# A change to a kernel

A Trainium2 kernel in Tile. Each change is traced through the code before it is run; then its result is given, and at the end why.

## The inputs

From the reference program:

~~~python
D_MODEL = 1024
BATCH = 1
SEQ = 512
DEPTH = 2
MEM_LEN = 256
HEAD_DIM = 64
N_SB_HEADS = 8
N_FOX_HEADS = 8
N_MEM_HEADS = 4
MEM_HEAD_DIM = 128
SB_W = N_SB_HEADS * HEAD_DIM
FOX_W = N_FOX_HEADS * HEAD_DIM
MEM_W = N_MEM_HEADS * MEM_HEAD_DIM
N_BRANCH = 3
IN_W = 3 * SB_W + 3 * FOX_W + N_FOX_HEADS + MEM_W
D_FF = ((8 * D_MODEL // 3 + 127) // 128) * 128
Q_BLOCK = 128
RMS_EPS = 1e-6
kernel_name = 'hybrid_sb_fox_mem_macaron'
_drawn_inputs = setup_inputs
def setup_inputs(seed: int = 0) -> dict:
    key = jax.random.key(seed)
    ks = jax.random.split(key, 32)
    L = DEPTH
    def w(k, shape, fan_in):
        return jax.random.normal(k, shape, jnp.float32) * (fan_in ** -0.5)
    def gain(k, shape):
        return 1.0 + 0.05 * jax.random.normal(k, shape, jnp.float32)
    return {
        'x': jax.random.normal(ks[0], (BATCH, SEQ, D_MODEL), jnp.float32),
        'mem': jax.random.normal(ks[1], (BATCH, MEM_LEN, D_MODEL), jnp.float32),
        'ffn1_pre_g': gain(ks[2], (L, D_MODEL)),
        'ffn1_post_g': gain(ks[3], (L, D_MODEL)),
        'ffn1_w_gate': w(ks[4], (L, D_MODEL, D_FF), D_MODEL),
        'ffn1_w_up': w(ks[5], (L, D_MODEL, D_FF), D_MODEL),
        'ffn1_w_down': w(ks[6], (L, D_FF, D_MODEL), D_FF),
        'mix_pre_g': gain(ks[7], (L, D_MODEL)),
        'mix_post_g': gain(ks[8], (L, D_MODEL)),
        'w_in': w(ks[9], (L, D_MODEL, IN_W), D_MODEL),
        'b_forget': 2.0 + 0.5 * jax.random.normal(ks[10], (L, N_FOX_HEADS), jnp.float32),
        'mem_norm_g': gain(ks[11], (D_MODEL,)),
        'w_mem_kv': w(ks[12], (L, D_MODEL, 2 * MEM_W), D_MODEL),
        'w_gate': w(ks[13], (L, D_MODEL, N_BRANCH * D_MODEL), D_MODEL),
        'b_gate': 0.02 * jax.random.normal(ks[14], (L, N_BRANCH * D_MODEL), jnp.float32),
        'w_br_sb': w(ks[15], (L, SB_W, D_MODEL), SB_W),
        'w_br_fox': w(ks[16], (L, FOX_W, D_MODEL), FOX_W),
        'w_br_mem': w(ks[17], (L, MEM_W, D_MODEL), MEM_W),
        'w_out': w(ks[18], (L, D_MODEL, D_MODEL), D_MODEL),
        'ffn2_pre_g': gain(ks[19], (L, D_MODEL)),
        'ffn2_post_g': gain(ks[20], (L, D_MODEL)),
        'ffn2_w_gate': w(ks[21], (L, D_MODEL, D_FF), D_MODEL),
        'ffn2_w_up': w(ks[22], (L, D_MODEL, D_FF), D_MODEL),
        'ffn2_w_down': w(ks[23], (L, D_FF, D_MODEL), D_FF),
    }
def setup_inputs(seed=0):
    import zlib
    import numpy as np
    out = dict(_drawn_inputs(seed))
    spreads = {}
    factors = {'mem_norm_g': 5.854, 'b_gate': 7.169}
    for name, (base, spread) in spreads.items():
        noise = np.random.default_rng([zlib.crc32(name.encode()), seed]).standard_normal(out[name].shape)
        drawn = base * np.exp(spread * noise) if base else spread * noise
        out[name] = __import__('jax').numpy.asarray(drawn.astype(out[name].dtype))
    for name, factor in factors.items():
        out[name] = (out[name] * factor).astype(out[name].dtype)
    return out
~~~

## The kernel

This version passes the check below. Parts that the changes do not touch are left out, as marked.

~~~python
import itertools
from contextlib import nullcontext, ExitStack, contextmanager
import concourse.bass as bass
import concourse.tile as tile
from concourse import mybir
from concourse.masks import make_identity
from concourse._compat import with_exitstack
F32 = mybir.dt.float32
F32R = mybir.dt.float32r
BF16 = mybir.dt.bfloat16
U16 = mybir.dt.uint16
AF = mybir.ActivationFunctionType
ALU = mybir.AluOpType
AX = mybir.AxisListType
PSUM = bass.MemoryType.PSUM
P = 128
EPS = 1e-6
@with_exitstack
def kernel_body(
    ctx: ExitStack,
    tc: tile.TileContext,
    x: bass.AP,
# ... lines 23 to 46 left out
):
    nc = tc.nc
    _, S, D = x.shape
    M = mem.shape[1]
    L = w_in.shape[0]
    NT = S // P
    ND = D // P
    MT = M // P
    HD = 64
    NP = 4
    NH = 8
    HEAD_ROWS = ((slice(0, HD), slice(HD, P), 0), (slice(HD, P), slice(0, HD), 1))
    NMH = 4
    NF = 22
    FC = 8
    NC = 2
    TRI = (0, 512, 896, 1152)
    TRIW = 1280
    QLO = (0, 128, 256, 256)
    cst = ctx.enter_context(tc.tile_pool(name="cst", bufs=1))
    sb = ctx.enter_context(tc.tile_pool(name="sb", bufs=1))
    ps = ctx.enter_context(tc.tile_pool(name="ps", bufs=1, space=PSUM))
    nc.scalar.preload_act_table_set("natural_log_exp_and_others")
    ident = cst.tile([P, P], F32, name="ident")
    make_identity(nc, ident)
    ident16 = cst.tile([P, P], BF16, name="ident16")
    eps_t = cst.tile([P, 1], F32, name="eps_t")
    nc.vector.memset(eps_t[:], D * EPS)
    one_t = cst.tile([P, 1], F32, name="one_t")
    nc.vector.memset(one_t[:], 1.0)
    causal16 = cst.tile([P, P], BF16, name="causal16")
    sel = cst.tile([104, NH], F32, name="sel")
    def tmp(name):
        return sb.tile([P, S], F32, tag="f32t", bufs=10, name=name)
    BUFS = {"u": 2, "v": 6, "q": 2, "k": 2, "o": 8, "tri": 2, "raw": 2, "rs": 1, "cs": 1, "wh": 4, "wl": 4, "f": 4}
    def stile(shape, tag, name, dt=F32R):
        return sb.tile(shape, dt, tag=tag, bufs=BUFS[tag], name=name)
    def blk(tag, name):
        return stile([P, 2, S], tag, name)
    def pbank(tag, name):
        return ps.tile([P, S], F32, tag=tag, bufs=4, name=name)
    gain_srcs = (ffn1_pre_g, ffn1_post_g, mix_pre_g, mix_post_g, ffn2_pre_g, ffn2_post_g)
    memg = cst.tile([P, ND], F32, name="memg")
    nbgate = cst.tile([P, L, 3 * ND], F32, name="nbgate")
    bgate = cst.tile([P, L, 3 * ND], F32, name="bgate")
    bfor = cst.tile([NH, L], F32, name="bfor")
    def vectors():
        vecs, n = tmp("vecs"), L * 3 * ND
        nc.gpsimd.dma_start(vecs[0:ND, 0:P], mem_norm_g.rearrange("(d p) -> d p", p=P))
        nc.gpsimd.dma_start(vecs[0:n, P:2 * P], b_gate.rearrange("l (d p) -> (l d) p", p=P))
        yield 0.0
        pt = pbank("z", "vecs_t")
        nc.tensor.transpose(pt[:, 0:ND], vecs[0:ND, 0:P], ident[0:ND, 0:ND])
        nc.tensor.transpose(pt[:, P:P + n], vecs[0:n, P:2 * P], ident[0:n, 0:n])
        nc.scalar.copy(memg[:], pt[:, 0:ND])
        nc.scalar.copy(bgate[:].rearrange("p l d -> p (l d)"), pt[:, P:P + n])
        nc.scalar.mul(nbgate[:].rearrange("p l d -> p (l d)"), pt[:, P:P + n], -1.0)
        yield 0.2
    def gain_row(i, l, tag, name):
        t = stile([P, D], tag, name, F32)
        nc.sync.dma_start(t[:], gain_srcs[i][l:l + 1, :].broadcast_to([P, D]))
        return t
    def more_constants():
# ... lines 110 to 112 left out
        later(nc.vector.memset(t0[:, :P], 0.0))
        nc.gpsimd.affine_select(out=t0[:, 256:256 + P], in_=t0[:, :P], pattern=[[-1, P]], compare_op=ALU.is_ge,
                                fill=-1e30, base=0, channel_multiplier=1)
        t1 = tmp("c1")
# ... lines 117 to 121 left out
        with nc.allow_non_contiguous_dma(reason="small vectors"):
            nc.gpsimd.dma_start(bfor[:], b_forget.rearrange("l h -> h l"))
    @contextmanager
    def in_order(*engines):
# ... lines 126 to 131 left out
        for e in engines:
            prev = next((i for i in reversed(traced[:at]) if i.engine == e.engine), None)
            for i in traced[at:]:
                if i.engine == e.engine:
                    if prev is not None:
                        tc.add_manual_dep(i, prev.name, nosync, reason="in_order")
                    prev = i
    HALVES = (slice(0, S // 2), slice(S // 2, S))
    FULL = slice(0, S)
    def split(h_ap, l_ap, src, scale=None, later=False):
        if scale is None:
            both = [nc.scalar.copy(h_ap, src)]
            make = lambda: nc.vector.tensor_tensor(l_ap, src, h_ap.bitcast(F32), ALU.subtract)
        else:
            both = [nc.scalar.activation(h_ap, src, AF.Copy, scale=scale)]
            make = lambda: nc.vector.scalar_tensor_tensor(l_ap, src, scale, h_ap.bitcast(F32), ALU.mult, ALU.subtract)
        if later:
            return make
        both.append(make())
        if Q.pinned:
            for ins in both:
                tc.keep_in_program_order(ins)
        return both
    def functions(name):
        tc.keep_in_program_order(nc.scalar.preload_act_table_set(name))
    def sigmoid_neg(t, z, c, direct):
        if direct:
            nc.scalar.activation(t, z, AF.Sigmoid, scale=-1.0, bias=bgate[:, c[0], c[1]:c[1] + 1])
            return
        b, minus = nbgate[:, c[0], c[1]:c[1] + 1], bgate[:, c[0], c[1]:c[1] + 1]
        nc.scalar.activation(t, z, AF.Abs, bias=b)
        nc.scalar.activation(t, t, AF.Exp, scale=-1.0)
        nc.scalar.activation(t, t, AF.Ln, bias=one_t[:])
        nc.vector.scalar_tensor_tensor(t, z, minus, t, ALU.max, ALU.add)
        nc.scalar.activation(t, t, AF.Exp, scale=-1.0, bias=minus)
    def mm3(pt, lh, ll, rh, rl, start, stop, free=False):
        nc.tensor.matmul(pt, lh, rh, start=start, stop=False, skip_group_check=free)
        nc.tensor.matmul(pt, lh, rl, start=False, stop=False, skip_group_check=free)
        nc.tensor.matmul(pt, ll, rh, start=False, stop=stop, skip_group_check=free)
    def gemm(pt, units, m, act, ks=None):
        last = sum(un.nk for un in units) - 1
        for un in units:
            for k in range(un.nk):
                kk = un.k0 + k
                if ks is not None and kk not in ks:
                    continue
                c = slice(m * P, (m + 1) * P)
                ah, al = act(kk)
                mm3(pt, un.h[:, k, c], un.l[:, k, c], ah, al, kk == 0, kk == last)
                yield 3 * pt.shape[1] * PE_US
    def quad_act(ts):
        return lambda k, c=FULL: (ts[k // 4][:, k % 4, 0, c], ts[k // 4][:, k % 4, 1, c])
    def list_act(ts):
        return lambda k, c=FULL: (ts[k][:, 0, c], ts[k][:, 1, c])
    PE_US = 1 / 2370.0
    class Unit:
        def __init__(self, src, k0, nk, c0, ncol, name, scale=None):
            self.tags, self.place = ("wh", "wl"), "raw"
            self.src, self.k0, self.nk, self.c0, self.ncol, self.name, self.scale = src, k0, nk, c0, ncol, name, scale
            self.h = self.raw = None
        def waits(self):
            return self.raw is None and self.h is None
        def fetch(self):
            if not self.waits():
                return
            Q.took(self.place, 1)
            self.raw = stile([P, self.nk, self.ncol], self.place, "raw_" + self.name, F32)
            nc.sync.dma_start(self.raw[:], self.src[self.k0 * P:(self.k0 + self.nk) * P, self.c0:self.c0 + self.ncol]
                              .rearrange("(k p) c -> p k c", p=P))
        def load(self):
            if self.h is not None:
                return
            self.fetch()
            self.split_from(self.raw[:])
            self.loaded()
        def loaded(self):
            self.raw = None
            Q.took(self.place, -1)
            Q.fetch_ahead()
        def split_from(self, raw, **how):
            shape = [P, self.nk, self.ncol]
            if isinstance(self.tags, str):
                both = stile([P, 2] + shape[1:], self.tags, "w_" + self.name)
                self.h, self.l = both[:, 0], both[:, 1]
            else:
                self.h = stile(shape, self.tags[0], "wh_" + self.name)[:]
                self.l = stile(shape, self.tags[1], "wl_" + self.name)[:]
            return split(self.h, self.l, raw, scale=self.scale, **how)
    class BlockUnit(Unit):
        BLOCKS = ((0, 0), (1, 0), (0, 0), (1, 1), (1, 1), (0, 0), (1, 0))
        def __init__(self, n, src, rows, k0, nk, ncol, keep, name, place="raw"):
            super().__init__(src, k0, nk, 0, ncol, name)
            self.n, self.rows, self.keep, self.fetched, self.place = n, rows, keep, False, place
            self.heir, self.behind, self.cast = None, False, None
        def inherits(self, un):
            un.heir, self.place = self, None
        def waits(self):
            return not self.fetched
        def block(self, dst, b):
            r = (b[0] * self.rows + self.k0) * P
            return nc.sync.dma_start(dst, self.src[r:r + self.nk * P, b[1] * self.ncol:(b[1] + 1) * self.ncol]
                                     .rearrange("(k p) c -> p k c", p=P))
        def fetch(self):
            if self.fetched:
                return
            self.fetched = True
            if self.n == 2:
                tc.keep_in_program_order(self.block(self.keep.get(self.k0), (0, 1)))
            if self.place is None:
                return
            Q.took(self.place, 1)
            self.raw = stile([P, self.nk, self.ncol], self.place, "raw_" + self.name, F32)
            self.block(self.raw[:], self.BLOCKS[self.n])
        def loaded(self):
            if self.heir is None:
                super().loaded()
            else:
                self.heir.raw, self.heir.place, self.raw = self.raw, self.place, None
# ... lines 250 to 264 left out
        def __init__(self, make):
            self.make, self.got = make, {}
        def get(self, *key):
            if key not in self.got:
                self.got[key] = self.make(*key)
            return self.got[key]
    def wpair(src, ktiles, c0, name, scale=None):
        return [Unit(src, k, min(4, ktiles - k), c0, 256, f"{name}_{k}", scale) for k in range(0, ktiles, 4)]
    RINGS = {"raw": BUFS["raw"], "o": 0, "v": 0}
    class Queue:
        AHEAD = 4
        def __init__(self):
            self.jobs, self.at, self.gen, self.hold = [], 0, None, False
            self.chains, self.t = [], 0.0
            self.fetched = {place: 0 for place in RINGS}
            self.pinned = False
            self.since = 0.0
        def add(self, units, run, ready=None):
            self.jobs.append((units, run, ready))
            return len(self.jobs)
# ... lines 285 to 303 left out
        def load_ahead(self, n=AHEAD):
            ahead, i = 0, self.at + 1
            while i < len(self.jobs) and ahead < n:
                for un in self.jobs[i][0]:
                    un.load()
                    ahead += 1
                i += 1
            self.hold = False
        def load_next(self, n):
            for units, _, _ in self.jobs[self.at + 1:]:
                for un in units:
                    if un.h is None:
                        if n == 0:
                            return
                        un.load()
                        n -= 1
        def fetch_ahead(self):
            for units, _, _ in self.jobs[self.at:]:
                for un in units:
                    if un.waits():
                        if un.place in RINGS and self.fetched[un.place] >= RINGS[un.place]:
                            return
                        un.fetch()
        def took(self, place, n):
            if place in RINGS:
                self.fetched[place] += n
        def until(self, n):
            while self.at < n and self.step(n) is not None:
                pass
        def past(self, n, us_, limit):
            self.until(n)
            while self.at == n and self.since < us_ and self.step(limit) is not None:
                pass
        def spawn(self, chain):
            self.chains.append([self.t, chain])
# ... lines 339 to 359 left out
    Q = Queue()
    hT = []
    hsave = nc.dram_tensor("hsave", (NT, P, D), F32, kind="Internal").ap()
    gsave = [nc.dram_tensor(f"gsave{l}", (ND, P, S), F32, kind="Internal").ap() for l in range(L)]
    HF = (slice(0, S), slice(S, D))
    FULL_D = slice(0, D)
    def new_h(name):
        hT[:] = [stile([P, D], "o", f"h{name}_{t}", F32) for t in range(NT)]
    assert D == 32 * 32
    RS = -16.0
# ... lines 370 to 383 left out
    class Sub:
        def __init__(self, name, g_post, g_pre, half, tag, slack=0.0):
            self.slack = slack
            self.name, self.g_post, self.g_pre, self.half, self.tag = name, g_post, g_pre, half, tag
            self.done, self.us, self.held = set(), [], {}
        def ready(self, tiles):
            return lambda: self.done.issuperset(tiles)
        def begin(self):
            self.fs = [stile([P, D], "f", f"f{self.name}_{t}", F32) for t in range(NT)]
        def gains(self, quick=False):
# ... lines 394 to 407 left out
            self.sf, self.sh = ([sb.tile([P, 6], F32, tag="ns" + x, bufs=NT, name=f"n{x}{self.name}_{t}")
                                 for t in range(NT)] for x in "fh")
        def squared(self, src, st, a, junk):
            nc.scalar.activation(junk, src, AF.Square, accum_out=st[:, a:a + 1])
        def scaled(self, dst, src, hf):
            c = RS * (0.5 if self.half else 1.0)
            nc.vector.scalar_tensor_tensor(dst, src, c, self.gp[:, HF[hf]], ALU.mult, ALU.mult)
        def alloc(self):
            if not self.us:
                self.us = [stile([P, 4, 2, S], "u", f"us_{self.name}_{i}") for i in range(2)]
        def result(self, t, hf, src):
            sq = tmp(f"sq{self.name}_{t}_{hf}")
            self.squared(src, self.sf[t], hf, sq[:])
            scale = lambda: self.scaled(self.fs[t][:, HF[hf]], src, hf)
            if t in self.held:
                self.held[t] = scale
            else:
                self.held[t] = None
                scale()
        def residual(self, t):
            r = rstd(self.sf[t], 0, 1, self.held[t])
            f, h = self.fs[t], hT[t]
            if self.g_pre is None:
                for c in HF if t < NT - 1 else (HF[1], slice(0, S // 2), slice(S // 2, S)):
                    nc.vector.scalar_tensor_tensor(h[:, c], f[:, c], r, h[:, c], ALU.mult, ALU.add)
                    nc.sync.dma_start(out[0, t * P:(t + 1) * P, c], h[:, c])
            else:
                nc.vector.scalar_tensor_tensor(h[:], f[:], r, h[:], ALU.mult, ALU.add)
                self.squared(h[:], self.sh[t], 0, f[:])
        def normed(self, t, parts=(FULL_D,)):
            r = rstd(self.sh[t], 0)
            for c in parts:
                nc.vector.scalar_tensor_tensor(self.fs[t][:, c], hT[t][:, c], r, self.gq[:, c], ALU.mult, ALU.mult)
        def turned(self, t):
            self.alloc()
            ts_ = slice(t * P, (t + 1) * P)
            for hf in range(2):
                pt = pbank("z", f"ut{self.name}_{t}_{hf}")
                for e in range(4):
                    d = 4 * hf + e
                    nc.tensor.transpose(pt[:, e * P:(e + 1) * P], self.fs[t][:, d * P:(d + 1) * P], ident[:])
                split(self.us[hf][:, :, 0, ts_], self.us[hf][:, :, 1, ts_],
                      pt[:].rearrange("p (e q) -> p e q", e=4), scale=RS)
            self.done.add(t)
        def chain(self, t):
            self.residual(t)
            if self.g_pre is not None:
                yield ("wait", W_H)
                self.normed(t)
                yield ("wait", W_U[t] + self.slack)
                self.turned(t)
                yield ("pe", 0.9)
    W_H, W_U = 4.8, (8.0, 7.0, 6.5, 4.5)
    NG = 2
    ORDER = (0, 2, 1, 3, 4, 5, 6)
    SUM = (0, 1, 2, 0, 2, 0, 0)
    TO = ((0, 0), (0, 0), (1, 1), (0, 1), (0, 1), (1, 1), (1, 0))
    park = [nc.dram_tensor(f"park{i}", (NT, P, D), F32, kind="Internal").ap() for i in range(2 * L)]
    def ffn(l, src, wg, wu, wd, dst, name, spare, parked, plan, aside=None):
# ... lines 467 to 471 left out
        def hidden_rows(i):
            if i not in hr:
                hr[i] = stile([P, FC // 2, S], ("k", "tri")[i // 2], f"hr{name}_{i}", F32)
            return hr[i]
        def hidden(f, pg, pu):
            s = tmp(f"s{name}_{f}")
            nc.scalar.activation(s[:], pg[:], AF.Silu)
            if f < f0:
                nc.vector.tensor_tensor(hidden_rows(2 * f // FC)[:, f % (FC // 2)], pu[:], s[:], ALU.mult)
                return
            nc.vector.tensor_tensor(s[:], pu[:], s[:], ALU.mult)
            hid[f] = blk(tags[f - f0], f"hid{name}_{f}")
            split(hid[f][:, 0], hid[f][:, 1], s[:])
            if f == NF - 1:
                tc.keep_in_program_order(nc.scalar.preload_act_table_set("natural_log_exp_and_others"))
# ... lines 487 to 511 left out
        def leave():
            if parked is not None:
                for t in range(NT):
                    nc.sync.dma_start(parked[t], hT[t][:])
            RINGS["o"] = 4
            Q.fetch_ahead()
        def back():
            RINGS["o"], RINGS["v"] = 0, 2
            new_h(f"f{name}")
            for t in range(NT):
                if parked is not None:
                    nc.sync.dma_start(hT[t][:], parked[t])
                else:
                    nc.sync.dma_start(hT[t][:], x[0, t * P:(t + 1) * P, :])
        def gates(f, ug, ms=range(2)):
            if ms[0] == 0:
                st[f] = [pbank("mm", f"pg{name}_{f + m}") for m in range(2)]
            for m in ms:
                yield from gemm(st[f][m][:], ug, m, act)
        def ups(f, uu, ms=range(2)):
            for m in ms:
                pu = pbank("mm", f"pu{name}_{f + m}")
                yield from gemm(pu[:], uu, m, act)
                hidden(f + m, st[f][m], pu)
        def block(i, j, part):
            return src.us[j][:, :, part, HALVES[i]]
        def sums():
            whole = lambda nm: stile([P, 4, S // 2], "f", nm + name, F32)[:]
            tt = nc.vector.tensor_tensor
            def fp32(i, j):
                t = whole(f"x{i}{j}")
                tt(t, block(i, j, 0).bitcast(F32), block(i, j, 1).bitcast(F32), ALU.add)
                return t
            def pair(n, t):
                h, l = (stile([P, 4, S // 2], "o" if n == 4 else "v", f"u{x}{name}_{n}")[:] for x in "hl")
                split(h, l, t)
                st["u", n] = h, l
# ... lines 549 to 567 left out
        def beside(gen, steps, every):
            for i, us_ in enumerate(gen):
                if i % every == every - 1:
                    next(steps, None)
                yield us_
        def in_product(n):
            if n in (0, 1, 6):
                i, j = ((0, 0), (0, 1), None, None, None, None, (1, 1))[n]
                return [block(i, j, part) for part in range(2)]
            return st["u", n]
# ... lines 578 to 660 left out
        def down_from(t, hf, pt):
            nc.scalar.copy(pt, dst.fs[t][:, HF[hf]])
# ... lines 663 to 680 left out
        DOWN = [(ci, n) for ns in ((0,), (1,), (2,), (3, 4), (5,), (6,)) for ci in range(NC) for n in ns]
# ... lines 682 to 734 left out
        def plain(f):
            ug = wpair(wg[l], ND, f * P, f"g{name}_{f}")
            uu = wpair(wu[l], ND, f * P, f"u{name}_{f}")
            return ug, uu
        def first_pair():
            ug, uu = plain(f0)
            some = st["some"] = sums()
            marks["early"] = ug + uu
            for un, place in zip(ug + uu, ("tri", "tri", (spare, spare), (spare, spare))):
                un.tags = place
            Q.add(ug + uu, lambda: halved(f0, ug, uu, 0), src.ready((0, 1)))
            Q.add([], lambda: beside(halved(f0, ug, uu, 1), itertools.islice(some, 4), 12), src.ready(range(NT)))
            marks["first"] = len(Q.jobs)
# ... lines 748 to 777 left out
    def down(w, ktiles, act, name, dst, marks, before, begun=None, aside=None):
        PAIRS = ((0, 1), (2, 3))
        def tiles(uns, hf, ts, done=None):
            pts = [pbank("mm", f"p{name}_{hf}_{t}") for t in ts]
            if begun is not None:
                for t, pt in zip(ts, pts):
                    begun(t, hf, pt[:])
            for un in uns:
                for k in range(un.nk):
                    kk = un.k0 + k
                    for t, pt in zip(ts, pts):
                        ah, al = act(kk, slice(t * P, (t + 1) * P))
                        mm3(pt[:], ah, al, un.h[:, k], un.l[:, k], kk == 0 and begun is None, kk == ktiles - 1,
                            free=begun is not None)
# ... lines 792 to 796 left out
        def late(uns, hf, t):
            Q.hold = True
            ends = t == NT - 1 and not marks["next"][0]
            yield from tiles(uns, hf, (t,), (lambda: Q.load_next(1)) if ends else None)
            Q.spawn(dst.chain(t))
            if ends:
                Q.hold = False
# ... lines 804 to 807 left out
        def first():
            for un in uns[1] + marks["next"][0]:
                un.load()
            before()
            dst.gains()
            yield from tiles(uns[0], 0, PAIRS[0])
        def second():
            again = iter(uns[2])
            yield from tiles(uns[1], 1, PAIRS[1], lambda: next(again).load())
# ... lines 817 to 826 left out
    mem_rstd = cst.tile([P, MT, 2], F32, name="mem_rstd")
    def mem_stats():
        for t in range(MT):
            raw, ss = stile([P, D], "rs", f"mstat_{t}", F32), mem_rstd[:, t]
            nc.sync.dma_start(raw[:], mem[0, t * P:(t + 1) * P, :])
            yield 0.0
            nc.scalar.activation(raw[:], raw[:], AF.Square, accum_out=ss[:, 0:1])
            nc.vector.tensor_scalar(ss[:, 0:1], ss[:, 0:1], 1.0 / D, EPS, ALU.mult, ALU.add)
    def mem_norm(l, mn):
        mn[:] = [stile([P, ND, M], "tri", f"mn{l}_{i}") for i in range(2)]
        raws = []
        if l == 0:
# ... lines 839 to 845 left out
        for t in range(MT):
            raw = stile([P, D], "v", f"mraw{l}_{t}", F32)
            nc.sync.dma_start(raw[:], mem[0, t * P:(t + 1) * P, :])
            nc.vector.tensor_scalar(raw[:], raw[:], mem_rstd[:, t, 1:2], None, ALU.mult)
            raws.append(raw)
        yield 0.0
        for i in range(ND // 2):
# ... lines 853 to 864 left out
    def mem_kv(l, mn, ks, vs):
        mact = lambda k: (mn[0][:, k], mn[1][:, k])
        def keys(c, un):
            kt = stile([P, 2, 2, M], "v", f"mk{l}_{c}")
            for m in range(2):
                pt = pbank("mm", f"pmk{l}_{c}_{m}")
                yield from gemm(pt[:, :M], un, m, mact)
                split(kt[:, 0, m], kt[:, 1, m], pt[:, :M])
            ks.append(kt)
        def values(un):
            pts = [pbank("mm", f"pmv{l}_{t}") for t in range(MT)]
            vs.extend(stile([P, 2, MT, 256], "v", f"mv{l}_{c}") for c in range(2))
            for un1 in un:
                for t, pt in enumerate(pts):
                    for k in range(un1.nk):
                        kk = un1.k0 + k
                        ah, al = mact(kk)
                        c = slice(t * P, (t + 1) * P)
                        mm3(pt[:], ah[:, c], al[:, c], un1.h[:, k], un1.l[:, k], kk == 0, kk == ND - 1)
                        yield 3 * S * PE_US
                    if un1 is un[-1]:
                        for c in range(2):
                            split(vs[c][:, 0, t], vs[c][:, 1, t], pt[:, c * 256:(c + 1) * 256])
        for c in range(2):
            un = wpair(w_mem_kv[l], ND, c * 256, f"mk{l}_{c}")
            Q.add(un, lambda c=c, un=un: keys(c, un))
        un = [Unit(w_mem_kv[l], k, 2, 512, S, f"mv{l}_{k}") for k in range(0, ND, 2)]
        return lambda: Q.add(un, lambda: values(un))
    def vproj(units, act, tiles, name):
        pt = pbank("mm", name)
        for i, t in enumerate(tiles):
            o = pt[:, i * 256:(i + 1) * 256]
            ts_ = slice(t * P, (t + 1) * P)
            for un in units:
                for k in range(un.nk):
                    ah, al = act(un.k0 + k)
                    first = i == 0 and un.k0 + k == 0
                    nc.tensor.matmul(o, ah[:, ts_], un.h[:, k], start=first, stop=False)
                    nc.tensor.matmul(o, ah[:, ts_], un.l[:, k], start=False, stop=False)
                    nc.tensor.matmul(o, al[:, ts_], un.h[:, k], start=False, stop=(i == 1 and un.k0 + k == ND - 1))
                    yield 768 * PE_US
        return pt
    def tri_tile(name):
        t = stile([P, 1 + 2 * TRIW // P, P], "tri", name)
        nc.gpsimd.memset(t[:, 0].bitcast(F32), 0.0)
        return t
    def tri_part(t, part, kt, lo=0):
        n = (1 + part) * TRIW // P if kt == NT - 1 else 1 + part * TRIW // P + TRI[kt] // P
        if lo:
            return t[:, 0:n + 1:n]
        return t[:, n:n + NT - kt]
    def attend(pv, j, vts, pj, tri, ot, name):
        r, rl, _ = HEAD_ROWS[j]
        for kt in reversed(range(NT)):
            lo = QLO[kt]
            v = vts[kt // 2][:, 2 * (kt % 2) + pj, 2 * j:2 * j + 2, :].rearrange("p e c -> p (e c)")
            for part in range(2):
                tc.keep_in_program_order(
                    nc.tensor.matmul(pv[:, lo:], v, tri_part(tri, part, kt, kt * P - lo), start=(kt == NT - 1 and part == 0),
                                     stop=(kt == 0 and part == 1), skip_group_check=True))
        s = tmp("s" + name)
        nc.scalar.copy(s[r], pv[rl])
        nc.vector.tensor_tensor(s[r], pv[r], s[r], ALU.add)
        split(ot[r, 0], ot[r, 1], s[r])
    def transposed(ptile, name):
        tri = tri_tile("pt" + name)
        for kt in reversed(range(NT)):
            pt = pbank("z", f"pt{name}_{kt}")
            for i in range(kt, NT):
                tc.keep_in_program_order(
                    nc.tensor.transpose(pt[:, i * P:(i + 1) * P], ptile[i][:, kt * P:(kt + 1) * P], ident[:]))
            split(tri_part(tri, 0, kt), tri_part(tri, 1, kt), pt[:, kt * P:].rearrange("p (a b) -> p a b", b=P))
        return tri
    CUT = NT * P + P
    def cuts(name):
        t = stile([P, CUT], "rs", "cut" + name, F32)
        nc.gpsimd.memset(t[:], 0.0)
        for c, before in ((CUT - 2 * P, 1), (CUT - P, 0)):
            o = t[:, c - before:c + P]
            nc.gpsimd.affine_select(out=o, in_=o, pattern=[[-1, P + before]], compare_op=ALU.not_equal, fill=1.0,
                                    base=before - 1, channel_multiplier=1)
        return t
    def stick_head(q, k, vts, pj, j, cut, ot, name):
        ptile = {}
        for rows in ((3,), (2,), (1, 0)):
            pz = pbank("z", f"z{name}_{rows[0]}")
            w0 = (rows[0] + 1) * P
            for i in rows:
                o = pz[:, (rows[0] - i) * 2 * P:][:, :max((i + 1) * P, 2 * P)]
                for kk in (j, 2 + j):
                    nc.tensor.matmul(o, q[:, j, i * P:(i + 1) * P], k[:, kk, :o.shape[1]], start=(i == rows[0] and kk == j),
                                     stop=(kk == 2 + j), skip_group_check=True)
            w = w0 + (len(rows) - 1) * P
            zr, t, n = pz[:, :w], tmp(f"t{name}_{rows[0]}"), tmp(f"n{name}_{rows[0]}")
            nc.gpsimd.memset(t[:, w - 1:w], 0.0)
            nc.scalar.activation(n[:, :w], zr, AF.Sigmoid, scale=-1.0)
            nc.scalar.activation(t[:, :w - 1], zr[:, :w - 1], AF.Sigmoid)
            if len(rows) > 1:
                nc.vector.memset(n[:, w0:w0 + 1], 0.0)
            c1 = CUT if len(rows) > 1 else CUT - P
            back, one = n[:, 1:w][:, ::-1], cut[:, c1 - w:c1 - 1][:, ::-1]
            nc.vector.tensor_tensor_scan(back, back, one, 0.0, ALU.mult, ALU.add)
            nc.vector.tensor_tensor(t[:, :w - 1], t[:, :w - 1], n[:, 1:w], ALU.mult)
            for i in rows:
                c = (rows[0] - i) * 2 * P
                ptile[i] = t[:, c:c + (i + 1) * P]
        yield ("pe", 1.4)
        yield ("wait", W_SB0)
        wt = transposed(ptile, name)
        yield ("pe", 1.1)
        yield ("wait", W_SB1)
        attend(pbank("mm", "pv" + name), j, vts, pj, wt, ot, name)
        yield ("pe", 1.2)
    def fox_pre(q, k, j, hd, cs, name):
        r, ro, _ = HEAD_ROWS[j]
        rs_ = slice(ro.start, min(ro.stop, 104))
        qk = stile([P, 2, S], "rs", "qk" + name)
        nc.gpsimd.tensor_copy(qk[r, 0], q[r, j])
        nc.gpsimd.tensor_copy(qk[r, 1], k[r, 2])
        nc.gpsimd.memset(qk[ro, 0].bitcast(F32), 1.0)
        nc.vector.tensor_scalar(qk[rs_, 1], cs[rs_].bitcast(F32), sel[rs_, hd:hd + 1], None, ALU.mult)
        return qk
    def fox_head(q, k, vts, pj, j, qk, ot, name, ahead):
        rc = slice(0, 104 if j == 0 else P)
        ptile = {}
        pzs = [pbank("z", f"z{name}_{i}") for i in range(NT)]
        for i, pz in enumerate(pzs):
            nc.tensor.matmul(pz[:, i * P:(i + 1) * P], ident16[:], causal16, start=True, stop=False,
                             skip_group_check=True)
        for i in reversed(range(NT)):
            pz = pzs[i]
            w = (i + 1) * P
            wp = max(w, 256)
            qs = slice(i * P, (i + 1) * P)
            nc.tensor.matmul(pz[:, :wp], q[:, j, qs], k[:, j, :wp], start=False, stop=False, skip_group_check=True)
            nc.tensor.matmul(pz[:, :wp], qk[rc, 0, qs], qk[rc, 1, :wp], start=False, stop=True, skip_group_check=True)
            st = sb.tile([P, 2], F32, tag="st", bufs=8, name=f"st{name}_{i}")
            nc.vector.tensor_reduce(st[:, 0:1], pz[:, :w], AX.X, ALU.max, negate=True)
            p = tmp(f"p{name}_{i}")
            nc.scalar.activation(p[:, :w], pz[:, :w], AF.Exp, bias=st[:, 0:1], accum_out=st[:, 1:2])
            nc.vector.reciprocal(st[:, 1:2], st[:, 1:2])
            nc.vector.tensor_scalar(p[:, :w], p[:, :w], st[:, 1:2], None, ALU.mult)
            ptile[i] = p
        yield ("pe", 1.5)
        yield ("wait", W_FX0)
        tri = transposed(ptile, name)
        yield ("pe", 1.1)
        yield ("wait", W_FX1)
        ahead()
        attend(pbank("mm", "pv" + name), j, vts, pj, tri, ot, name)
        yield ("pe", 1.2)
    def mem_head(q, ks, vs, hd, ot, name, begun):
        scale = P ** -0.5
        pts = []
        for i2 in range(NT // 2):
            pz = pbank("z", f"z{name}_{i2}")
            for e in range(2):
                i = 2 * i2 + e
                qs = slice(i * P, (i + 1) * P)
                kk = ks[hd // 2]
                mm3(pz[:, e * M:(e + 1) * M], q[:, 0, qs], q[:, 1, qs],
                    kk[:, 0, hd % 2], kk[:, 1, hd % 2], e == 0, e == 1)
            st = sb.tile([P, 4], F32, tag="st4", bufs=4, name=f"st{name}_{i2}")
# ... lines 1028 to 1030 left out
            for e in range(2):
                c = slice(e * M, (e + 1) * M)
                nc.scalar.activation(p[:, c], pz[:, c], AF.Exp, bias=st[:, e:e + 1], scale=scale,
                                     accum_out=st[:, 2 + e:3 + e])
            nc.vector.reciprocal(st[:, 2:4], st[:, 2:4])
            for e in range(2):
                c = slice(e * M, (e + 1) * M)
                nc.vector.tensor_scalar(p[:, c], p[:, c], st[:, 2 + e:3 + e], None, ALU.mult)
            pts.append(p)
        yield ("pe", 1.3)
        yield ("wait", W_MM0)
        begun()
        tri = stile([P, 2, MT * S], "tri", "pt" + name)
        for kt in range(MT):
            pt = pbank("z", f"pt{name}_{kt}")
            for i in range(NT):
                a = (i % 2) * M + kt * P
                tc.keep_in_program_order(
                    nc.tensor.transpose(pt[:, i * P:(i + 1) * P], pts[i // 2][:, a:a + P], ident[:]))
            c = slice(kt * S, (kt + 1) * S)
            split(tri[:, 0, c], tri[:, 1, c], pt[:])
        yield ("pe", 0.9)
        yield ("wait", W_MM1)
        pv = pbank("mm", "pv" + name)
        for kt in range(MT):
            c = slice(kt * S, (kt + 1) * S)
            vc = slice((hd % 2) * P, (hd % 2 + 1) * P)
            v = vs[hd // 2]
            mm3(pv[:], v[:, 0, kt, vc], v[:, 1, kt, vc], tri[:, 0, c], tri[:, 1, c], kt == 0, kt == MT - 1)
        split(ot[:, 0], ot[:, 1], pv[:])
        yield ("pe", 1.3)
    W_SB0, W_SB1 = 13.0, 5.5
    W_FX0, W_FX1 = 6.5, 4.7
    W_MM0, W_MM1 = 6.0, 6.0
    W_K = 4.0
    FOX = (2, 3, 0, 1)
    def forget_cumsum(l, fl, holder):
        pt = pbank("mm", f"pfl{l}")
        for t in range(NT):
            tc.keep_in_program_order(nc.tensor.transpose(pt[:NH, t * P:(t + 1) * P], fl[:, t], ident[:]))
        yield 0.3
        a, b, y = tmp(f"fa{l}")[:NH], tmp(f"fb{l}")[:NH], bfor[:, l:l + 1]
        nc.scalar.activation(a, pt[:NH], AF.Abs, bias=y)
        if holder["direct"]:
            functions("natural_log_exp_and_others")
        tc.keep_in_program_order(nc.scalar.activation(a, a, AF.Exp, scale=-1.0))
        tc.keep_in_program_order(nc.scalar.activation(a, a, AF.Ln, bias=one_t[:NH]))
        if holder["direct"]:
            functions("sigmoid_and_others")
        nc.vector.tensor_scalar(b, pt[:NH], y, 0.0, ALU.add, ALU.min)
        nc.vector.tensor_tensor_scan(b, b, a, 0.0, ALU.add, ALU.subtract)
        cs = stile([P, S], "cs", f"cs{l}")
        nc.gpsimd.memset(cs[:].bitcast(F32), 0.0)
        nc.scalar.copy(cs[0:NH], b)
        nc.vector.tensor_tensor(cs[32:32 + NH], b, cs[0:NH].bitcast(F32), ALU.subtract)
        for c in (0, 32):
            nc.gpsimd.tensor_copy(cs[64 + c:64 + c + NH], cs[c:c + NH])
        holder["cs"] = cs
    def mixing(l, src, ks, vs, rest, dst):
        act = lambda k, c=FULL: quad_act(src.us)(k, c)
        st, marks = {}, {}
        def q_mem(c, un):
            for m in range(2):
                i = 2 * c + m
                pt = pbank("mm", f"pqm{l}_{i}")
                yield from gemm(pt[:], un, m, act)
                qm = blk("qk"[m], f"qm{l}_{i}")
                split(qm[:, 0], qm[:, 1], pt[:])
                st.setdefault("qm", []).append(qm)
        def v_gates(br, c, un):
            st["fl"] = sb.tile([P, NT, NH], F32, tag="fl", bufs=1, name=f"fl{l}")
            for t in range(NT):
                if t % 2 == 0:
                    vt = stile([P, 4, 4, HD], "v", f"v{l}_{br}_{c}_{t // 2}")
                    st.setdefault(("v", br, c), []).append(vt)
                pt = pbank("mm", f"pv{l}_{br}_{c}_{t}")
                for un1 in un:
                    for k in range(un1.nk):
                        kk = un1.k0 + k
                        ah, al = act(kk, slice(t * P, (t + 1) * P))
                        mm3(pt[:, :un1.ncol], ah, al, un1.h[:, k], un1.l[:, k], kk == 0, kk == ND - 1)
                        yield 3 * un1.ncol * PE_US
                e = 2 * (t % 2)
                split(vt[:, e:e + 2, 0:4:3, :], vt[:, e:e + 2, 1:3, :],
                      pt[:, :4 * HD].rearrange("p (a e c) -> p a e c", a=2, e=2))
                nc.vector.tensor_copy(st["fl"][:, t], pt[:, 4 * HD:4 * HD + NH])
        def v_half(br, c, un):
            for i in range(NT // 2):
                vt = stile([P, 4, 4, HD], "v", f"v{l}_{br}_{c}_{i}")
                st.setdefault(("v", br, c), []).append(vt)
                pt = yield from vproj(un, act, (2 * i, 2 * i + 1), f"pv{l}_{br}_{c}_{i}")
                split(vt[:, :, 0:4:3, :], vt[:, :, 1:3, :], pt[:].rearrange("p (a e c) -> p a e c", a=4, e=2))
        def proj(key, un, scale):
            nm = f"{key[0]}{l}_{key[1]}_{key[2]}"
            pt = pbank("mm", "p" + nm)
            yield from gemm(pt[:], [un], 0, act)
            if key[0] == "q":
                t = st[key] = blk("q", nm)
                for r, ro, j in HEAD_ROWS:
                    split(t[r, j], t[ro, j], pt[r], scale=scale)
            else:
                twice = key[1] == 0
                t = st[key] = stile([P, 4 if twice else 3, S], "k", nm)
                for r, ro, j in HEAD_ROWS:
                    split(t[r, j], t[r, 2 + j if twice else 2], pt[r])
                    if twice:
                        nc.gpsimd.tensor_copy(t[ro, j::2], t[r, j::2])
                    else:
                        nc.gpsimd.tensor_copy(t[ro, j], t[r, j])
        def project_v(br, p):
            base = br * 1536 + 1024 + p // 2 * 2 * P
            if (br, p) == (1, FOX[0]):
                un = [Unit(w_in[l], k, min(3, ND - k), base, 2 * P + NH, f"v{l}_{br}_{p}_{k}")
                      for k in range(0, ND, 3)]
                Q.add(un, lambda: v_gates(br, p // 2, un))
            else:
                un = wpair(w_in[l], ND, base, f"v{l}_{br}_{p}")
                Q.add(un, lambda: v_half(br, p // 2, un))
        def project(br, p):
            base = br * 1536
            marks["before", br, p] = len(Q.jobs)
            for x, off, scale in (("q", 0, 0.125), ("k", 512, None)):
                un1 = Unit(w_in[l], 0, ND, base + off + p * P, P, f"{x}{l}_{br}_{p}")
                marks[br, p] = Q.add([un1], lambda x=x, un1=un1, scale=scale: proj((x, br, p), un1, scale))
                if (br, p, x) == (1, FOX[0], "k"):
                    Q.add([], lambda: forget_cumsum(l, st["fl"], st))
        def merge(br, w_br, dp, apart=False, saved=False):
# ... lines 1158 to 1160 left out
            def sigmoid(m):
                d = 2 * dp + m
                nm = f"{l}_{br}_{d}"
                pg = pbank("mm", "pg" + nm)
                yield from gemm(pg[:], ug, m, act)
                gate[m] = tmp("ga" + nm)
                sigmoid_neg(gate[m][:], pg[:], (l, br * ND + d), st.get("direct"))
                if saved:
                    nc.sync.dma_start(gsave[l][d], gate.pop(m)[:])
            def run():
                if br == 2 and dp == 0:
                    st["merged"] = [stile([P, 2, S], "f", f"mg{l}_{i}", F32) for i in range(ND // 2)]
                    st["ms"] = []
                if saved:
                    for m in range(2):
                        gate[m] = tmp(f"gb{l}_{2 * dp + m}")
                        nc.sync.dma_start(gate[m][:], gsave[l][2 * dp + m])
                for m in range(2):
                    d = 2 * dp + m
# ... lines 1180 to 1182 left out
                    a = gate[m]
                    pb = pbank("mm", "pb" + nm)
                    yield from gemm(pb[:], ub, m, list_act(st["o", br]))
                    md = st["merged"][d // 2][:, d % 2]
# ... lines 1187 to 1191 left out
                    if br == 1:
                        mt = blk("v" if d < 4 else "qk"[d % 2], f"ms{l}_{d}")
                        split(mt[:, 0], mt[:, 1], md)
                        st["ms"].append(mt)
            if not apart:
                return Q.add(ug + ub, run)
# ... lines 1198 to 1210 left out
        for i, (br, _) in enumerate(heads):
# ... lines 1212 to 1227 left out
        def reload():
            dst.begin()
            new_h(f"m{l}")
            for i in range(NT):
                nc.sync.dma_start(hT[i][:], hsave[i])
        down(w_out[l], ND, lambda k, c=FULL: list_act(st["ms"])(k, c), f"wo{l}", dst, marks, reload)
        def run():
# ... lines 1235 to 1238 left out
            def mems():
                def head(i):
                    Q.until(marks["qm", i // 2])
                    return mem_head(st["qm"][i], ks, vs, i, st["o", 2][i], f"m{l}_{i}",
                                    lambda: Q.until(marks["values"]))
                def part(g):
                    for kind, us_ in g:
                        yield (kind, us_)
                        if kind == "wait":
                            return
                gen = head(0)
                yield from part(gen)
                for i in range(NMH):
# ... lines 1252 to 1254 left out
                    for kind, us_ in gen:
                        if kind == "wait" and i + 1 == NMH:
                            Q.past(marks[0, 0], W_K, marks[0, 1])
                            functions("sigmoid_and_others")
# ... lines 1259 to 1263 left out
            def stick(p, j):
                return stick_head(st["q", 0, p], st["k", 0, p], st["v", 0, p // 2], p % 2, j, st["cut"], st["o", 0][p],
                                  f"s{l}_{p}_{j}")
            def pre(at, j):
                if j == 2:
                    at, j = at + 1, 0
                p = FOX[at] if at < NP else None
                if (p, j) not in fx and ("k", 1, p) in st:
                    fx[p, j] = fox_pre(st["q", 1, p], st["k", 1, p], j, 2 * p + j, st["cs"], f"{l}_{p}_{j}")
            def fox(at, j):
                pre(at, j)
                p = FOX[at]
                return fox_head(st["q", 1, p], st["k", 1, p], st["v", 1, p // 2], p % 2, j, fx[p, j], st["o", 1][p],
                                f"f{l}_{p}_{j}", lambda: pre(at, j + 1))
# ... lines 1278 to 1295 left out
    LAYERS = range(L)
# ... lines 1297 to 1302 left out
    def warm(n):
        for _ in range(n):
            tc.keep_in_program_order(nc.tensor.matmul(wps[:], wsb[:, 0:P], wsb[:, 0:S], start=True, stop=True))
    def begin():
# ... lines 1307 to 1325 left out
        def turn(t, hf):
            ts_ = slice(t * P, (t + 1) * P)
            pt = pbank("z", f"utx_{t}_{hf}")
            for e in range(4):
                d = 4 * hf + e
                nc.tensor.transpose(pt[:, e * P:(e + 1) * P], sub.fs[t][:, d * P:(d + 1) * P], ident[:])
            lows[t, hf] = split(sub.us[hf][:, :, 0, ts_], sub.us[hf][:, :, 1, ts_],
                                pt[:].rearrange("p (e q) -> p e q", e=4), scale=RS, later=True)
        def stats(t):
            sub.squared(hT[t][:], sub.sh[t], 0, sub.fs[t][:])
            return rstd(sub.sh[t], 0)
        def scaled(t, hf, r):
            nc.vector.scalar_tensor_tensor(sub.fs[t][:, HF[hf]], hT[t][:, HF[hf]], r, sub.spread[hf][:], ALU.mult, ALU.mult)
# ... lines 1339 to 1370 left out
        for t, us_ in ((2, 6.5), (3, 3.2)):
            yield ("wait", us_)
            if t == 3:
                more_constants()
            sub.turned(t)
            yield ("pe", 0.9)
    PLAN = 6 * [("G", 0)] + [("U", 0), ("G", 0), ("m", 0)] + 5 * [("U", 0)] + [("G", 1), ("U", 0)] + 5 * [("G", 1)]
# ... lines 1378 to 1383 left out
    def boundary(before, must, limit):
        Q.until(before["late"])
        Q.weave(None, limit, must)
# ... lines 1387 to 1406 left out
        for part, units in zip(mb["next"], (mc["early"][:2], mc["early"][2:])):
# ... lines 1408 to 1410 left out
_INS = ['x', 'mem', 'ffn1_pre_g', 'ffn1_post_g', 'ffn1_w_gate', 'ffn1_w_up', 'ffn1_w_down',
# ... lines 1412 to 1414 left out
def kernel(**inputs):
# ... lines 1416 to 1420 left out
    for name in _INS:
        a = _np.ascontiguousarray(inputs[name])
        arrays[f"in_{name}_dram"] = a
        args.append(nc.dram_tensor(f"in_{name}_dram", a.shape, mybir.dt.from_np(a.dtype), kind="ExternalInput").ap())
    args.append(nc.dram_tensor("out_0_dram", (1, 512, 1024), F32, kind="ExternalOutput").ap())
# ... lines 1426 to 1430 left out
~~~

## The check

Each version is built for the chip and then run in the instruction-level simulator with its race detector on. The run must end, and the outputs must be finite and agree with the reference within bounds. A version can fail by a data race, a semaphore race, a deadlock, NaN or inf, wrong values, a read of memory that it has not written, or a refusal by the build. The simulator fills memory that was never written with NaN and refuses most reads of bytes that still belong to an earlier tile. Tile gives a tile its slot at its first write; tiles of one tag take their slots in the order in which the code first writes them, while other ready work may be reordered; a deadlock over slots is found when the kernel is built.

## Change 1, to the kernel above

~~~diff
--- before.py
+++ after.py
@@ -77,7 +77,7 @@
     causal16 = cst.tile([P, P], BF16, name="causal16")
     sel = cst.tile([104, NH], F32, name="sel")
     def tmp(name):
-        return sb.tile([P, S], F32, tag="f32t", bufs=10, name=name)
+        return sb.tile([P, S], F32, tag="f32t", bufs=8, name=name)
     BUFS = {"u": 2, "v": 6, "q": 2, "k": 2, "o": 8, "tri": 2, "raw": 2, "rs": 1, "cs": 1, "wh": 4, "wl": 4, "f": 4}
     def stile(shape, tag, name, dt=F32R):
         return sb.tile(shape, dt, tag=tag, bufs=BUFS[tag], name=name)
@@ -913,7 +913,19 @@
         if lo:
             return t[:, 0:n + 1:n]
         return t[:, n:n + NT - kt]
-    def attend(pv, j, vts, pj, tri, ot, name):
+    STEP, LAST = 3 * P, (NT - 1) * 4 * P
+    def square_part(t, part, kt, lo=0):
+        c = kt * STEP + kt * P
+        return t[:, part, c - lo:c + (NT - kt) * P]
+    def turn_out(words, w, planes):
+        both = words[:, :w].bitcast(U16).rearrange("p (k h) -> p h k", h=2)
+        nc.scalar.copy(planes[:, :w].bitcast(U16).rearrange("p (h k) -> p h k", h=2), both)
+    def block_words(word, i):
+        blocks = word[:, :LAST + P].rearrange("p (a q) -> p a q", q=P)[:, i:i + 3 * i + 1:3]
+        return blocks.bitcast(U16).rearrange("p a (q h) -> p h a q", h=2)
+    def turn_over(planes, w, over):
+        nc.sync.dma_start_transpose(over[:, :w].bitcast(U16).rearrange("p (r q) -> p r q", q=P), planes[:, :w].bitcast(U16))
+    def attend(pv, j, vts, pj, tri, ot, name, tri_part=tri_part):
         r, rl, _ = HEAD_ROWS[j]
         for kt in reversed(range(NT)):
             lo = QLO[kt]
@@ -945,7 +957,7 @@
                                     base=before - 1, channel_multiplier=1)
         return t
     def stick_head(q, k, vts, pj, j, cut, ot, name):
-        ptile = {}
+        groups = []
         for rows in ((3,), (2,), (1, 0)):
             pz = pbank("z", f"z{name}_{rows[0]}")
             w0 = (rows[0] + 1) * P
@@ -965,15 +977,25 @@
             back, one = n[:, 1:w][:, ::-1], cut[:, c1 - w:c1 - 1][:, ::-1]
             nc.vector.tensor_tensor_scan(back, back, one, 0.0, ALU.mult, ALU.add)
             nc.vector.tensor_tensor(t[:, :w - 1], t[:, :w - 1], n[:, 1:w], ALU.mult)
-            for i in rows:
-                c = (rows[0] - i) * 2 * P
-                ptile[i] = t[:, c:c + (i + 1) * P]
+            groups.append((rows, w, t, n))
         yield ("pe", 1.4)
         yield ("wait", W_SB0)
-        wt = transposed(ptile, name)
-        yield ("pe", 1.1)
+        for _, w, t, n in groups:
+            turn_out(t, w, n)
+            turn_over(n, w, t)
         yield ("wait", W_SB1)
-        attend(pbank("mm", "pv" + name), j, vts, pj, wt, ot, name)
+        word = stile([P, LAST + P], "tri", "pw" + name, F32)
+        nc.gpsimd.memset(word[:, LAST - 2 * P:LAST], 0.0)
+        for rows, w, t, _ in groups:
+            over = t[:, :w].bitcast(U16).rearrange("p (h r q) -> p h r q", h=2, q=P)
+            for i in rows:
+                c = (rows[0] - i) * 2
+                nc.scalar.copy(block_words(word, i), over[:, :, c:c + i + 1])
+        tri = stile([P, 2, LAST + P], "tri", "pt" + name)
+        for c in (slice(8 * P, LAST + P), slice(0, 7 * P)):
+            split(tri[:, 0, c], tri[:, 1, c], word[:, c])
+        yield ("wait", W_SB2)
+        attend(pbank("mm", "pv" + name), j, vts, pj, tri, ot, name, square_part)
         yield ("pe", 1.2)
     def fox_pre(q, k, j, hd, cs, name):
         r, ro, _ = HEAD_ROWS[j]
@@ -1059,7 +1081,7 @@
             mm3(pv[:], v[:, 0, kt, vc], v[:, 1, kt, vc], tri[:, 0, c], tri[:, 1, c], kt == 0, kt == MT - 1)
         split(ot[:, 0], ot[:, 1], pv[:])
         yield ("pe", 1.3)
-    W_SB0, W_SB1 = 13.0, 5.5
+    W_SB0, W_SB1, W_SB2 = 7.0, 7.0, 5.0
     W_FX0, W_FX1 = 6.5, 4.7
     W_MM0, W_MM1 = 6.0, 6.0
     W_K = 4.0
~~~

### Trace

1. The diff, in order.
 - `tmp`: tag "f32t" goes from 10 slots to 8.
 - New helpers: `STEP`, `LAST` = 1536, `square_part`, `turn_out`, `block_words`, `turn_over`. `attend` gains a `tri_part` parameter that defaults to the old function.
 - `stick_head`: `ptile` becomes `groups`, which keeps both `t` and `n`. The PE transposes in "z" banks are replaced by an ACT plane copy, a DMA transpose on the sync queue, ACT block copies into `word` (tag "tri"), and two splits into a new `tri` (tag "tri", [P, 2, 1664]). `yield ("pe", 1.1)` goes and a third wait comes in.
 - Constants: `W_SB0, W_SB1, W_SB2 = 7.0, 7.0, 5.0`.

2. Names. `attend(..., tri_part=tri_part)` evaluates its default at the `def`, after `def tri_part`, so the name is bound. `W_SB2` is assigned later in `kernel_body`, but before any generator runs. `U16` is in the imports. Fox still calls `attend` with the old layout, and `transposed` still builds it.

3. Widths of the groups. `rows=(3,)` gives w0 = 512 and w = 512. `(2,)` gives w = 384. `(1, 0)` gives w0 = 256 and w = 384, with row 1 at columns 0..255 and row 0 at 256..383. Is every column of `t` and `n` written before `turn_out`? `t[:, w-1:w]` is memset and `t[:, :w-1]` comes from the Sigmoid. `n[:, :w]` is written by the first activation and is then overwritten whole by `planes[:, :w]`. No column is missing.

4. `turn_out(t, w, n)`. The source view is [P, 2, w], with h the half of each word. The destination puts w low halves first and then w high halves, 2w uint16 in all, which is exactly n[:, :w]. ACT computes in fp32, and every uint16 is below 2^24, so the copy is exact. Both operands are in SBUF, so the 4-byte PSUM write rule does not apply. The last reader of the old `n` is the VectorE multiply into `t`, a hazard that Tile tracks.

5. `turn_over(n, w, t)`. The input is [128, 2w] uint16 and the output is [128, 2w/128, 128], that is 8 blocks for w = 512 and 6 for w = 384. The Trainium skill's DMA page asks of a crossbar transpose a 2-byte dtype, partitions a multiple of 16, an SBUF destination, 32-byte alignment and HWDGE issue. `nc.sync`, 128 partitions, 256-byte blocks and 2048-byte tiles meet all of these. Both operands are distinct tiles, so nothing overlaps. The same page warns of two transposing streams; every printed transpose is issued from SP, so there is one stream. Its write to `t` follows the ACT read in `turn_out` through the tracked dependency.

6. Result of the transpose, taken blockwise: out[p, r, q] = in[q, 128r + p]. Viewed as "p (h r q)", half h of block r holds that half of the word t[q, 128r + p]. That is key on partitions and query on the free axis, the orientation of `nc.tensor.transpose(pt[...], ptile[i][:, kt * P:...])` before.

7. `block_words(word, i)` picks blocks `i : 4i+1 : 3`. For i = 0 this is {0}; i = 1 {1, 4}; i = 2 {2, 5, 8}; i = 3 {3, 6, 9, 12}. The sources `over[:, :, c:c+i+1]` are: i = 3, c = 0, four blocks of four; i = 2, three of three; i = 1, c = 0, blocks 0..1; i = 0, c = 2, block 2, which is columns 256..383. Shapes are [P, 2, i+1, 128] on both sides. With q stepping two halves and h one, each word is rebuilt with its halves in place. The patterns have three free dims, the same number as the v splits.

8. Does `square_part` read what was written? Key tile kt and query tile i lie in block i + 3kt. kt = 0 reads blocks 0..3, kt = 1 reads 4..6, kt = 2 reads 8..9. For kt = 3, lo = 384 - 256 = 128, so columns 1408..1663 are read, blocks 11 and 12. The memset covers 1280..1535, blocks 10 and 11. The splits copy 8..12 and 0..6. Block 7 is never written, and neither the splits nor `attend` touch it. The read of padding block 11 therefore returns zero.

9. Shapes against `pv[:, lo:]`: kt = 3, 256 against 256; kt = 2, 1024..1279, 256; kt = 1, 512..895, 384; kt = 0, 512. All agree, and `start` on kt = 3 clears the bank's bits as before, with the later columns overwriting where clear.

10. Space per partition. The "tri" slot was 21 × 512 = 10752 bytes and becomes 13312, so two slots add 5120. "f32t" drops 2 × 2048 = 4096. Net growth is 1024 bytes. Printed large tags beforehand: f32t 20480, u 32768, v 24576, q 8192, k 16384, o 32768, tri 21504, raw 8192, rs 4096, cs 2048, wh 16384, wl 16384, f 16384, total 220160. That already exceeds 208 KiB (212992), yet the kernel builds, so the 16 KiB reserve is not taken in full here. After the change it is 221184, plus about 2.5 KiB of small tiles, against 229376 active bytes. The exact limit is not shown; the cut in `tmp` looks sized for it, and a refusal stays a small residue.

11. Slots of "f32t". A stick head now holds six tiles (t and n of three groups) until its block copies, out of eight. If head B is traced while A waits, B's first two tiles get slots and the rest wait for A. Can A free its tiles without B? Their last readers are the copies into `word`, which need the DMA and one "tri" slot. None of these needs a tile of B. `s` of an older head may queue behind B's tiles, but that delays only a "mm" bank, not the release of A's tiles. No cycle shows here.

12. Slots of "tri". `word` and `tri` of one head are alive together, which fills both. With older head A holding its `tri`, B's `word` takes the free slot and B's `tri` waits for A's `attend`. That `attend` is kept in program order on PE; it is traced before B's `attend` when the chains keep their order, since both use the same waits. The next `word` then takes the slot that B's splits free.

13. A neighbour of another kind? If a fox or mem tile took a "tri" slot before a stick head's `tri` and its matmuls were traced after that head's pinned `attend`, a cycle would close. The Sigmoid table calls (`functions("sigmoid_and_others")` at the last mem head) suggest that stick heads run as a phase after the mem heads, and a stick head reaches `word` only 14 µs after it starts, against W_MM1 = 6.0. The interleaving in `weave`, `run` and the lines after `fox` is left out, so this remains an open risk and not a finding.

14. Removed block: `transposed` used "z" banks with evacuating splits. With it go all its accesses; the new path uses no PSUM before `pv`, so no bank is left unevacuated.

15. Weighing. Bytes, layout, zero padding and dtype reinterpretation all close. The riskiest new access is the kt = 3 moving read of block 11, closed by `nc.gpsimd.memset(word[:, LAST - 2 * P:LAST], 0.0)`. What is left is a slot deadlock in unseen interleaving, and after it a space refusal. The forecast is a pass with moderate confidence.

Verdict before the run: it passes the check (chance of passing: 66 in 100).

### Result

The version passed the check. It also gave the right result on a Trainium2 chip.

## Why change 1 passed

A near version was refused by the build:

~~~text
ValueError: Not enough space for pool "sb" with 218.75 kb per partition, max_allocated=0 in MemoryType.SB. There was 218.28125 kb per partition left
  Pool allocated at kernel.py:67
  line 1449, in kernel: kernel_body(tc, *args)
~~~

From that version to this one:

~~~diff
--- before.py
+++ after.py
@@ -78,5 +78,5 @@
     sel = cst.tile([104, NH], F32, name="sel")
     def tmp(name):
-        return sb.tile([P, S], F32, tag="f32t", bufs=9, name=name)
+        return sb.tile([P, S], F32, tag="f32t", bufs=8, name=name)
     BUFS = {"u": 2, "v": 6, "q": 2, "k": 2, "o": 8, "tri": 2, "raw": 2, "rs": 1, "cs": 1, "wh": 4, "wl": 4, "f": 4}
     def stile(shape, tag, name, dt=F32R):
@@ -985,6 +985,5 @@
             turn_over(n, w, t)
         yield ("wait", W_SB1)
-        tri = stile([P, 2, LAST + P], "tri", "pt" + name)
-        word = tri[:, 1].bitcast(F32)
+        word = stile([P, LAST + P], "tri", "pw" + name, F32)
         nc.gpsimd.memset(word[:, LAST - 2 * P:LAST], 0.0)
         for rows, w, t, _ in groups:
@@ -993,4 +992,5 @@
                 c = (rows[0] - i) * 2
                 nc.scalar.copy(block_words(word, i), over[:, :, c:c + i + 1])
+        tri = stile([P, 2, LAST + P], "tri", "pt" + name)
         for c in (slice(8 * P, LAST + P), slice(0, 7 * P)):
             split(tri[:, 0, c], tri[:, 1, c], word[:, c])
~~~

The likeliest break was SBUF space in pool "sb". `tri = stile([P, 2, LAST + P], ...)` needs 2 × 1664 × 4 = 13312 bytes, while the old slot was 21 × 512 = 10752, so the two "tri" slots add 5120 bytes. `bufs=8` instead of 10 in `tmp` gives back 2 × 2048 = 4096.

The near version had `bufs=9` and was refused: 218.75 KiB wanted, 218.28125 left, 480 bytes short. Its `word` was a view of `tri`; the separate `word` here is 6656 bytes under the same tag, smaller than `tri`, so it adds nothing to the pool. Only the `bufs` line changes the total: one slot of 2 KiB less gives 216.75 KiB, with 1.53125 KiB spare. The rule, that slots of a tag take the size of its largest tile, belongs to Tile's allocator; the limit is the message's. The SBUF page's ≈208 KiB usable is what is left after a 16 KiB DMA scratch; in this build 218.28125 KiB was left for the pool, and that is the limit that counts here.

The near version never ran, so its in-place splits are untested (not run). In this version the layout also holds: for key tile 3, `square_part` reads zeroed block 11, covered by `nc.gpsimd.memset(word[:, LAST - 2 * P:LAST], 0.0)`.

The trace in hindsight. The forecast was right. Steps 5 to 9 decided it by closing the data path; step 10 found the space risk but left it open.

Step 10 is false in "against 229376 active bytes": the room left for pool "sb" was 223520 bytes. The message implies 216.75 KiB = 221952 bytes for that pool, 768 above the listed 221184, so the step's "about 2.5 KiB of small tiles" is too much for "sb" alone and is near the truth only with the tiles of pool "cst" counted in.

Step 11 is false in "holds six tiles (t and n of three groups) until its block copies": the last reader of `n` is `turn_over(n, w, t)`, so three `t` tiles remain by then.

Steps 12 and 13 rested on the left-out `weave` and `run`; the pass settles their deadlock doubt for this build, as it settles the space doubt.

To carry over. When a change enlarges a tile under a shared tag and cuts another tag's `bufs` to pay for it, multiply the largest tile by the slots for each tag and compare the pool's new total with the room the build reports.
